# A change to a kernel

A Trainium2 kernel in raw Bass. Each change is traced through the code before it is run; then its result is given, and at the end why.

## The inputs

From the reference program:

~~~python
D_MODEL = 1024
BATCH = 1
SEQ = 128
DEPTH = 2
DEC_BATCH = 1
DEC_SEQ = 512
PAST_LEN = 128
GRID_W = 64
Q_BLOCK = 128
EPS = 1e-6
ROPE_THETA = 10000.0
N_MLA = (DEPTH + 1) // 2
N_GQA = DEPTH // 2
MLA_HEADS = 16
MLA_NOPE = 64
MLA_ROPE = 32
MLA_V = 64
Q_LORA = 384
KV_LORA = 256
KV_DIM = KV_LORA + MLA_ROPE
MLA_SCALE = 1.0 / math.sqrt(MLA_NOPE + MLA_ROPE)
GQA_HEADS = 16
GQA_KV_HEADS = 4
GQA_GROUP = GQA_HEADS // GQA_KV_HEADS
GQA_HEAD_DIM = 64
GQA_SCALE = 1.0 / math.sqrt(GQA_HEAD_DIM)
N_GROUPS = 4
EXPERTS_PER_GROUP = 4
N_EXPERTS = N_GROUPS * EXPERTS_PER_GROUP
TOP_K = 2
EXPERT_FF = 256
kernel_name = "hybrid_mla_gqa_hmoe_diffusion_step"
_drawn_inputs = setup_inputs
def setup_inputs(seed: int = 0) -> dict:
    key = jax.random.key(seed)
    ks = iter(jax.random.split(key, 40))
    f32 = jnp.float32
    D = D_MODEL
    def nrm(shape, scale):
        return scale * jax.random.normal(next(ks), shape, f32)
    def gain(shape):
        return 1.0 + 0.05 * jax.random.normal(next(ks), shape, f32)
    return {
        "x_prompt": nrm((BATCH, SEQ, D), 1.0),
        "x_sample": nrm((DEC_BATCH, DEC_SEQ, D), 1.0),
        "cache_mla": nrm((DEC_BATCH, N_MLA, PAST_LEN, KV_DIM), 1.0),
        "cache_gqa": nrm((DEC_BATCH, N_GQA, PAST_LEN, 2, GQA_KV_HEADS, GQA_HEAD_DIM), 1.0),
        "c": nrm((DEC_BATCH, D), 1.0),
        "c_ctx": nrm((D,), 1.0),
        "ada_w": nrm((DEPTH, D, 6 * D), 0.5 * D ** -0.5),
        "ada_b": nrm((DEPTH, 6 * D), 0.01),
        "norm_mix": gain((DEPTH, D)),
        "norm_ffn": gain((DEPTH, D)),
        "mla_w_dq": nrm((N_MLA, D, Q_LORA), D ** -0.5),
        "mla_q_norm": gain((N_MLA, Q_LORA)),
        "mla_w_uq": nrm((N_MLA, Q_LORA, MLA_HEADS * (MLA_NOPE + MLA_ROPE)), Q_LORA ** -0.5),
        "mla_w_dkv": nrm((N_MLA, D, KV_DIM), D ** -0.5),
        "mla_kv_norm": gain((N_MLA, KV_LORA)),
        "mla_w_uk": nrm((N_MLA, KV_LORA, MLA_HEADS, MLA_NOPE), KV_LORA ** -0.5),
        "mla_w_uv": nrm((N_MLA, KV_LORA, MLA_HEADS, MLA_V), KV_LORA ** -0.5),
        "mla_w_o": nrm((N_MLA, MLA_HEADS * MLA_V, D), (MLA_HEADS * MLA_V) ** -0.5),
        "gqa_w_qkv": nrm((N_GQA, D, (GQA_HEADS + 2 * GQA_KV_HEADS) * GQA_HEAD_DIM), D ** -0.5),
        "gqa_q_norm": gain((N_GQA, GQA_HEAD_DIM)),
        "gqa_k_norm": gain((N_GQA, GQA_HEAD_DIM)),
        "gqa_w_o": nrm((N_GQA, GQA_HEADS * GQA_HEAD_DIM, D), (GQA_HEADS * GQA_HEAD_DIM) ** -0.5),
        "moe_w_group": nrm((DEPTH, D, N_GROUPS), D ** -0.5),
        "moe_b_group": nrm((DEPTH, N_GROUPS), 0.01),
        "moe_w_expert": nrm((DEPTH, D, N_EXPERTS), D ** -0.5),
        "moe_b_expert": nrm((DEPTH, N_EXPERTS), 0.01),
        "moe_w_gate": nrm((DEPTH, N_EXPERTS, D, EXPERT_FF), D ** -0.5),
        "moe_w_up": nrm((DEPTH, N_EXPERTS, D, EXPERT_FF), D ** -0.5),
        "moe_w_down": nrm((DEPTH, N_EXPERTS, EXPERT_FF, D), EXPERT_FF ** -0.5),
        "final_norm": gain((D,)),
    }
def setup_inputs(seed=0):
    import zlib
    import numpy as np
    out = dict(_drawn_inputs(seed))
    spreads = {}
    factors = {'cache_mla': 4.451,
     'cache_gqa': 5.08,
     'ada_b': 3.662,
     'mla_q_norm': 8.0,
     'gqa_q_norm': 8.0,
     'moe_b_group': 5.744,
     'moe_b_expert': 8.0}
    for name, (base, spread) in spreads.items():
        noise = np.random.default_rng([zlib.crc32(name.encode()), seed]).standard_normal(out[name].shape)
        drawn = base * np.exp(spread * noise) if base else spread * noise
        out[name] = __import__('jax').numpy.asarray(drawn.astype(out[name].dtype))
    for name, factor in factors.items():
        out[name] = (out[name] * factor).astype(out[name].dtype)
    return out
~~~

## The kernel

This version passes the check below. Parts that the changes do not touch are left out, as marked.

~~~python
from contextlib import ExitStack
import numpy as np
import concourse.bass as bass
from concourse import mybir
F32 = mybir.dt.float32
I32 = mybir.dt.int32
ALU = mybir.AluOpType
ACT = mybir.ActivationFunctionType
AX = mybir.AxisListType
ds = bass.ds
P = 128
D = 1024
KD = D // P
NTILE = 5
LAT = NTILE - 1
# ... lines 16 to 19 left out
HEADS = 16
NOPE, ROPE, VD = 64, 32, 64
# ... lines 22 to 25 left out
NG, EPG = 4, 4
NE = NG * EPG
NR = NG + NE
# ... lines 29 to 31 left out
SLOT_TILES = (PAIRS - NE) // P + NE
GRID_W = 64
BANK = 512
SLOT = 4096
NSLOT = 4
ADA_ITEMS = 12
PARTS = ((0, 2), (2, 5), (5, 6))
PART_ENDS = (4, 10, 12)
NQ, NK = HEADS * HD, KVH * HD
SCALE = (QD ** -0.5, HD ** -0.5)
ROUNDS = (SLOT_TILES - 2) // 2
LOOPED = 2 * ROUNDS
MASKED = -3.0e38
C_ID, C_ONE, C_TRI, C_CM = 0, P, 2 * P, 3 * P
C_SM = C_CM + LAT * ROPE
C_CG = C_SM + LAT * ROPE
C_SG = C_CG + LAT * HD
# ... lines 49 to 55 stand in the diff
def bmid(ap, n):
    return ap.unsqueeze(1).broadcast_to([ap.shape[0], n, ap.shape[1]])
def blast(ap, n):
    return ap.unsqueeze(2).broadcast_to([ap.shape[0], ap.shape[1], n])
def split(ap, a):
    return ap.rearrange("p (a b) -> p a b", a=a)
A_HEADS = HEADS * KEYS + NKEYT * D + 3 * TOK
# ... lines 63 to 66 left out
R_FREE = R_W + 2 * NTILE
R_M = R_FREE + NTILE * (NG + NE + NG + NE + 2 * EPG + 4 + NG + 2 * EPG + 2 * NE)
MATRICES = (("dq", "dkv", "uk", "uv", "uq0", "uq1", "wo0", "wo1"), ("qkv0", "qkv1", "qkv2", "gwo0", "gwo1"))
def program(nc, ctx, A, O):
    def sb(name, cols, dt=F32):
        return ctx.enter_context(nc.sbuf_tensor(name, [P, cols], dt))
# ... lines 73 to 75 left out
    def S(name, layer=None):
        key = name if layer is None else f"{name}_{layer}"
        if key not in sems:
            sems[key] = ctx.enter_context(nc.semaphore(key))
        return sems[key]
    const = sb("const", C_END)
    X = sb("X", NTILE * D)
# ... lines 83 to 91 left out
    ring = sb("ring", NSLOT * SLOT)
    ssq, rstd, st = sb("ssq", NTILE), sb("rstd", NTILE), sb("st", 2 * NTILE)
    hst, hsum, hinv = sb("hst", HEADS), sb("hsum", HEADS), sb("hinv", HEADS)
    pst = sb("pst", 3 * (HEADS + KVH))
    arena = sb("arena", ARENA)
    expert, slot_i = sb("expert", SLOT_TILES, I32), sb("slot_i", 2 * NTILE, I32)
    rounds = sb("rounds", 2, I32)
    ps = ctx.enter_context(nc.psum_tensor("ps", [P, 8 * BANK], F32))
# ... lines 100 to 102 left out
    ident, ones, tri = const[:, C_ID:C_ID + P], const[:, C_ONE:C_ONE + P], const[:, C_TRI:C_TRI + P]
    def bank(b, n=BANK, at=0):
        return ps[:, b * BANK + at:b * BANK + at + n]
# ... lines 106 to 120 left out
    e_junk, e_r = ar(11 * D, D), ar(12 * D, 1600)
# ... lines 122 to 124 left out
    w_pair = e_r[:, R_W:R_W + 2 * NTILE]
    ffn_junk = ar(18432, D)
    mod_raw = (ar(9 * D, 2 * BANK), ar(19632, 2 * BANK))
    xn = [lambda t, o=o: ar(o + (t % 2) * D, D) for o in (0, 9728)]
    hT = [lambda t, o=o: ar(o + (2 + t % 2) * D, D) for o in (0, 9728)]
    def pbuf(h, n):
        return Pb[:, (h % 2) * LKEYS:(h % 2) * LKEYS + n]
    def ptbuf(h, n):
        return PT[:, (h % 2) * LKEYS:(h % 2) * LKEYS + n]
    def spair(h, n):
        return ps[:, (h % 2) * 2 * BANK:(h % 2) * 2 * BANK + n]
    def scores(h, keys):
        return split(spair(h, 2 * BANK), 2)[:, :, 0:keys // 2] if keys > P else split(spair(h, keys), 1)
    def oT_block(h):
        b = h // 2
        return ps[64 * (h % 2):64 * (h % 2) + 64, 6 * BANK + b * P:6 * BANK + (b + 1) * P]
    place, uses, order = {}, [0] * NSLOT, []
    def item(name):
        s = len(order) % NSLOT
        uses[s] += 1
        place[name] = (s, 32 * uses[s], len(order))
        order.append(name)
    def use_of(n):
        kind, l, t = order[n]
# ... lines 149 to 152 left out
        return S("ring_used"), sum(x[0] not in ("gu", "dn", "ada") for x in order[:n + 1])
    ada_first = ([(0, n) for n in range(PART_ENDS[1])], [(1, n) for n in range(PART_ENDS[0], PART_ENDS[1])])
    ada_ranks = [[(l, n) for n in range(PART_ENDS[1], PART_ENDS[2])] for l in range(2)]
    ada_routing = ([(1, n) for n in range(PART_ENDS[0])], [])
    for l in range(2):
        for a in ada_first[l]:
            item(("ada", *a))
        for n in MATRICES[l]:
# ... lines 161 to 175 stand in the diff
    def wait_landed(pe, name, more=0, less=0):
        s, v, _ = place[name]
        pe.wait_ge(S(f"ring_landed{s}"), more + (v - less))
    def rounds_needed(eng, l):
        eng.wait_ge(S("routed", l), 1)
        return eng.value_load(rounds[0:1, 0:1], min_val=1, max_val=ROUNDS)
# ... lines 182 to 186 left out
    for n in (*MATRICES[0], *MATRICES[1]):
        cols_of.setdefault(n, (BANK, BANK * int(n[-1]) if n[-1].isdigit() else 0))
    first_inputs = [(vecb[0:VB_END, :], A["vec_b"]), (const[:], A["const"])]
    inputs = [(X[:, 0:D], A["x_prompt"][0]), (split(X[:, D:], LAT), A["x_sample"][0].rearrange("(t p) n -> p t n", p=P)),
# ... lines 191 to 194 left out
    for l in range(2):
        inputs.append((rbias[:, l * NR:l * NR + NG], A["moe_b_group"][l:l + 1, :].broadcast_to([P, NG])))
        inputs.append((rbias[:, l * NR + NG:(l + 1) * NR], A["moe_b_expert"][l:l + 1, :].broadcast_to([P, NE])))
    block = ctx.enter_context(nc.Block())
    @block.sync
    def _(sp):
        def free(n, R=None):
            if n < NSLOT:
                return
            kind, l, t = order[n - NSLOT]
            if kind not in ("gu", "dn"):
                sp.wait_ge(*use_of(n - NSLOT))
                return
            sp.wait_ge(S("gu_done" if kind == "gu" else "y_done", l), R * 2 + (t - LOOPED + 1))
            sp.nop().then_inc(S("slots_used"), 1)
            with sp.Fori(0, ROUNDS) as i:
                with sp.If(i >= R):
                    sp.nop().then_inc(S(f"ring_landed{n % NSLOT}"), 32)
        def load(name, src, cols, off, R=None):
            s, _, n = place[name]
            free(n, R)
# ... lines 216 to 219 left out
            sp.dma_start(w[:, 0:ha], src[:, 0:ha, off:off + cols]).then_inc(S(f"ring_landed{s}"), 16)
            sp.dma_start(w[:, ha:kk], src[:, ha:kk, off:off + cols]).then_inc(S(f"ring_landed{s}"), 16)
        def load_gu(l, t, e):
            s = place[("gu", l, t)][0]
            w = split(ring[:, s * SLOT:(s + 1) * SLOT], KD)
            for m, name in enumerate(("moe_w_gate", "moe_w_up")):
                src = A[name][l][ds(e, 1)].rearrange("e (k p) n -> p (e k) n", p=P)
                sp.dma_start(w[:, :, m * FF:(m + 1) * FF], src).then_inc(S(f"ring_landed{s}"), 16)
        def load_dn(l, t, e):
            s = place[("dn", l, t)][0]
            w = split(ring[:, s * SLOT:s * SLOT + 2 * D], 2)
            src = A["moe_w_down"][l][ds(e, 1)].rearrange("e (k p) n -> p (e k) n", p=P)
            for k in range(2):
                sp.dma_start(w[:, k:k + 1], src[:, k:k + 1]).then_inc(S(f"ring_landed{s}"), 16)
        def load_rows(l, t, u, used=None):
            if used is not None:
                sp.wait_ge(S("xs_used", l), used)
            sp.dma_start(e_xs[:, (u % 2) * D:(u % 2 + 1) * D], slots[ds(t * P, P), :]).then_inc(S(f"xs_landed{u % 2}", l), 16)
        def expert_of(t):
            return sp.value_load(expert[0:1, ds(t, 1)], min_val=0, max_val=NE - 1)
# ... lines 240 to 258 stand in the diff
            load_rows(l, 1, 1)
            e = expert_of(0)
            sp.wait_ge(S("ada_made"), 2 * ADA_ITEMS if l else ADA_ITEMS + PART_ENDS[0])
            load_gu(l, 0, e)
            def turn(t, u, before=None):
                e, e_next = expert_of(t), expert_of(t + 1)
                if u:
                    sp.wait_ge(S("gu_done", l), t)
# ... lines 267 to 269 left out
                if u >= 2:
                    sp.wait_ge(S("y_done", l), t - 1 if before is None else before)
# ... lines 272 to 274 left out
            with sp.Fori(1, ROUNDS) as i:
                with sp.If(i < R):
                    for u in range(2):
                        turn(i * 2 + u, u + 2)
            before = sp.value_load(rounds[0:1, 1:2], min_val=1, max_val=LOOPED - 1)
            for t in range(LOOPED, SLOT_TILES - 1):
                turn(R * 2 + (t - LOOPED), t, before if t == LOOPED else R * 2 + (t - LOOPED - 1))
# ... lines 282 to 288 stand in the diff
            sp.dma_start(dst, e_h[:, t * D:(t + 1) * D]).then_inc(S("results_stored"), 16)
        sp.wait_ge(S("results_stored"), 16 * NTILE)
    @block.gpsimd
    def _(pool):
        pool.memset(zeros[:], 0.0).then_inc(S("zero_made"), 1)
        pool.wait_ge(S("zero_made"), 1)
        pool.wait_ge(S("ada_made"), PART_ENDS[1])
        for t in range(SLOT_TILES):
            pool.dma_start(split_rows(slots[t * P:(t + 1) * P, :]), bmid(zeros[:], KD)).then_inc(S("table_zeroed"), 16)
# ... lines 298 to 300 left out
        nc.gpsimd.tensor_copy(split(m_kT[64:96, :], HEADS), bmid(m_krT[64:96, :], HEADS)).then_inc(S("rope_keys"), 1)
# ... lines 302 to 319 left out
    def _(act):
# ... lines 321 to 326 left out
        def square(t, junk):
            act.activation(junk, xt(t), ACT.Square, accum_out=ssq[:, t:t + 1]).then_inc(S("squared"), 1)
# ... lines 329 to 333 left out
        def mod_out(items):
            for l, n in items:
                g = ADA_ITEMS * l + n
                act.wait_ge(S("ada_made"), g + 1)
                if g >= 2:
                    act.wait_ge(S(f"mod_raw_out{n % 2}"), 16 * (g // 2))
                raw = mod_raw[g >= PART_ENDS[1]][0:2, (n % 2) * BANK:(n % 2 + 1) * BANK]
                act.activation(raw, bank(4 + n % 2)[0:2, :], ACT.Copy).then_inc(S("ada_out"), 1)
                act.wait_ge(S("ada_out"), g + 1)
                half = slice((n % 2) * BANK, (n % 2 + 1) * BANK)
                act.dma_start(modraw[l][n // 2, :, half], raw).then_inc(S(f"mod_raw_out{n % 2}"), 16)
# ... lines 345 to 360 left out
        def scale(l, t):
            if t == 0:
                act.wait_ge(S("weighted"), l + 1)
            act.wait_ge(S(f"gathered{t % 2}", l), 32 * (t // 2 + 1))
            a = e_g[:, 2 * (t % 2) * D:(2 * (t % 2) + 1) * D]
            act.activation(a, a, ACT.Copy, scale=w_pair[:, t:t + 1]).then_inc(S("scaled"), 1)
        def heads(l, it, keys, before_end=None):
            past = tiles_before(l, it)
# ... lines 369 to 380 stand in the diff
                    before_end()
            out(1)
        def early_squares(l):
            act.wait_ge(S("mix_out"), tiles_before(l, LAT))
            for t in range(LAT):
                square(t, ffn_junk)
        def experts(l):
# ... lines 388 to 394 left out
            root(f"ffn{l}", 0, LAT)
            def hT_out(t):
# ... lines 397 to 399 left out
                act.activation(e_hT[:, (t % 2) * D:(t % 2 + 1) * D], ps[:, 0:D], ACT.Copy).then_inc(S("hT_out", l), 1)
            hT_out(0)
            act.wait_ge(S("mix_out"), tiles_before(l, NTILE))
            square(LAT, ffn_junk)
            root(f"ffn{l}", LAT, NTILE, 1)
            for t in range(1, NTILE):
                hT_out(t)
            mod_out(ada_ranks[l])
            act.wait_ge(S("shifted", l), 1)
            act.activation(r_ex, r_sh, ACT.Exp).then_inc(S("r_exp", l), 1)
            mod_out(ada_routing[l])
# ... lines 411 to 415 left out
            def sil(t, u):
                act.wait_ge(S("gu_done", l), t + 1)
                act.activation(e_sil[:, (u % 2) * FF:(u % 2 + 1) * FF], bank(2 + u % 2, FF), ACT.Silu).then_inc(S("sil_ready", l), 1)
            def y_out(t, u, r, last=False):
# ... lines 420 to 422 left out
                act.activation(y, ps[:, 6 * BANK:8 * BANK], ACT.Copy).then_inc(S("y_out", l), 1)
# ... lines 424 to 429 left out
            R = rounds_needed(act, l)
            sil(0, 0)
            with act.Fori(0, ROUNDS) as i:
                with act.If(i < R):
                    for u in range(2):
                        sil(i * 2 + (u + 1), u + 1)
                        y_out(i * 2 + u, u, i)
            for k in range(SLOT_TILES - LOOPED):
                if k + 1 < SLOT_TILES - LOOPED:
# ... lines 439 to 447 stand in the diff
            act.wait_ge(S("turned", 0), t + 2)
            if t >= 0:
                for m in range(3):
                    act.activation(m_qlT[:, m * TOK + t * P:m * TOK + (t + 1) * P], bank(4, P, m * P), ACT.Identity,
                                   scale=colb[:, VB_QN + m:VB_QN + m + 1])
# ... lines 453 to 459 stand in the diff
        for v in range(2):
            rows_in(gate_rows[:, v * D:(v + 1) * D], 0, 2, v, S("gates_a", 0))
        turned_m(-1)
        for t in range(NTILE):
            act.wait_ge(S("projected", 0), t + 1)
            act.activation(m_junk[:, 0:QL], bank(2, QL), ACT.Square, accum_out=pst[:, 0:1])
            act.activation(m_junk[:, QL:QL + KVL], bank(3, KVL), ACT.Square, accum_out=pst[:, 1:2]).then_inc(S("proj_squared", 0), 1)
# ... lines 467 to 475 left out
        for m in range(HEADS // 2):
            act.wait_ge(S("k_made"), m + 1)
            act.activation(m_kT[0:64, 2 * m * KEYS:(2 * m + 1) * KEYS], spair(m, KEYS)[0:64], ACT.Copy).then_inc(S("k_even"), 1)
        for j in range(0, NKEYT, 2):
            act.wait_ge(S("v_made"), j + 1)
            act.activation(m_V[:, j * D:(j + 1) * D], ps[:, 4 * BANK:6 * BANK], ACT.Copy).then_inc(S("v_even"), 1)
        act.wait_ge(S("rope_keys"), 1)
        def ql(it):
            act.activation(split(qls, 3), split(m_qlT, 3)[:, :, ds(it * P, P)], ACT.Copy).then_inc(S("ql_ready"), 1)
        def q_stage(it):
            act.wait_ge(S("q_made"), it + 1)
            act.activation(split(q_tok, 4), split(ps[:, 0:4 * BANK], 4)[:, :, 0:4 * QD], ACT.Copy, scale=SCALE[0])\
                .then_inc(S("q_out"), 1)
            act.wait_ge(S("q_turned"), it + 1)
            act.activation(qT[0:QD, 0:D], ps[0:QD, 0:D], ACT.Copy).then_inc(S("q_ready", 0), 1)
# ... lines 491 to 494 left out
        with act.Fori(0, LAT - 1) as i:
            heads(0, i + 1, LKEYS, lambda: ql(i + 2))
            q_stage(i + 2)
        heads(0, LAT, LKEYS, lambda: early_squares(0))
# ... lines 499 to 528 left out
        for t in range(NTILE):
# ... lines 530 to 534 left out
            act.activation(g_V[:, j * NK:(j + 1) * NK], bank(4, NK, NK), ACT.Copy).then_inc(S("proj_out", 1), 1)
# ... lines 536 to 547 left out
        def q_stage_g(it):
            act.activation(split(qT[:, 0:D], 8), split(g_qT, 8)[:, :, ds(it * P, P)], ACT.Copy).then_inc(S("q_ready", 1), 1)
# ... lines 550 to 568 left out
    def _(dve):
        def settle():
            dve.drain()
        dve.wait_ge(S("cols_turned"), 1)
        nc.vector.tensor_copy(colb[:], bank(7, VB_END)).then_inc(S("cols_ready"), 1)
        def modulation(l, part):
# ... lines 575 to 578 left out
            nc.vector.tensor_tensor(m, m, mod_vec[0:rows, 0:P], ALU.add)
            settle()
            nc.vector.scalar_tensor_tensor(m, m, mod_vec[0:rows, 2 * P:2 * P + 1], mod_vec[0:rows, P:2 * P],
                                           ALU.add, ALU.mult).then_inc(S("mod_ready"), 1)
            if part == 0:
                dve.wait_ge(S("mod_turned"), l + 1)
                nc.vector.tensor_copy(modc[:, 2 * MODV * l:2 * MODV * (l + 1)], bank(6, 2 * MODV)).then_inc(S("mod_cols"), 1)
                settle()
        def row_stats(name, a, b, batch=0):
            phase, first = STATS[name]
            dve.wait_ge(S("squared"), NTILE * phase + b)
            nc.vector.tensor_scalar(st[:, a:b], ssq[:, a:b], 1.0 / D, EPS, ALU.mult, ALU.add).then_inc(S("mean"), 1)
            dve.wait_ge(S("root"), first + batch + 1)
            nc.vector.reciprocal(rstd[:, a:b], st[:, NTILE + a:NTILE + b])
            settle()
# ... lines 594 to 597 left out
        def mod_cols(l, t):
# ... lines 599 to 602 left out
            for k in range(KD):
                at = 2 * MODV * l + KD * v + k
                last = nc.vector.tensor_scalar(hT[l](t)[:, k * P:(k + 1) * P], ps[:, k * P:(k + 1) * P],
                                               modc[:, at + MODV:at + MODV + 1], modc[:, at:at + 1], ALU.mult, ALU.add)
            last.then_inc(S("hT_ready", l), 1)
        def rope(out0, out1, cs, sn):
            nc.vector.tensor_tensor(out0, cs[..., 0], sn[..., 1], ALU.subtract)
            return nc.vector.tensor_tensor(out1, sn[..., 0], cs[..., 1], ALU.add)
        def residual(l, it, kind):
            dve.wait_ge(S("mixed"), tiles_before(l, it) + 1)
            mix = ps[:, 6 * BANK:8 * BANK]
            nc.vector.tensor_tensor(mix, mix, gate_rows[:, kind * D:(kind + 1) * D], ALU.mult)
            settle()
# ... lines 616 to 622 stand in the diff
                    dve.wait_ge(S("scored"), past * HEADS + h + 1)
                    nc.vector.tensor_reduce(hst[:, h:h + 1], scores(h, keys), AX.XY, ALU.max, negate=True)\
                        .then_inc(S("max_ready"), 1)
                if 0 <= h - 1 < HEADS:
                    j = h - 1
                    dve.wait_ge(S("exp_ready"), past * HEADS + j + 1)
                    nc.vector.reciprocal(hinv[:, j:j + 1], hsum[:, j:j + 1])
# ... lines 630 to 641 stand in the diff
            dve.wait_ge(S("proj_squared", 0), t + 1)
            nc.vector.tensor_scalar(pst[:, 2:3], pst[:, 0:1], 1.0 / QL, EPS, ALU.mult, ALU.add)
            nc.vector.tensor_scalar(pst[:, 3:4], pst[:, 1:2], 1.0 / KVL, EPS, ALU.mult, ALU.add).then_inc(S("proj_mean", 0), 1)
            dve.wait_ge(S("proj_root", 0), t + 1)
            nc.vector.reciprocal(pst[:, 6:8], pst[:, 4:6])
            settle()
# ... lines 648 to 651 left out
            nc.vector.tensor_scalar(m_ql[:, (t % 2) * QL:(t % 2 + 1) * QL], bank(2, QL), pst[:, 6:7], None, ALU.mult)
            nc.vector.scalar_tensor_tensor(key[:, 0:KVL], bank(3, KVL), pst[:, 7:8], kvn_row[:], ALU.mult, ALU.mult)
            pe_ = bank(3, ROPE, KVL)
            if t == 0:
                nc.vector.tensor_copy(key[:, KVL:KV], pe_).then_inc(S("proj_out", 0), 1)
            else:
                cs, sn = m_rope[:, 0:ROPE], m_rope[:, ROPE:2 * ROPE]
                at = (t - 1) * ROPE
                nc.vector.tensor_tensor(cs, pe_, const[:, C_CM + at:C_CM + at + ROPE], ALU.mult)
                nc.vector.tensor_tensor(sn, pe_, const[:, C_SM + at:C_SM + at + ROPE], ALU.mult)
                settle()
                out = split(key[:, KVL:KV], ROPE // 2)
                rope(out[..., 0], out[..., 1], split(cs, ROPE // 2), split(sn, ROPE // 2)).then_inc(S("proj_out", 0), 1)
            settle()
        def post_g(t):
            W = NQ + NK
            qk = g_qk[:, (t % 2) * W:(t % 2 + 1) * W]
            heads_ = HEADS + KVH
            dve.wait_ge(S("proj_out", 1), t + 1)
            nc.vector.tensor_tensor(g_a, qk, qk, ALU.mult)
            settle()
            nc.vector.tensor_reduce(pst[:, 0:20], split(g_a, heads_), AX.X, ALU.add)
            settle()
            nc.vector.tensor_scalar(pst[:, 20:40], pst[:, 0:20], 1.0 / HD, EPS, ALU.mult, ALU.add).then_inc(S("proj_mean", 1), 1)
            dve.wait_ge(S("proj_root", 1), t + 1)
            nc.vector.reciprocal(pst[:, 0:20], pst[:, 40:60])
            settle()
            nc.vector.tensor_tensor(split(qk, heads_), split(qk, heads_), blast(pst[:, 0:20], HD), ALU.mult)
            settle()
            nc.vector.tensor_tensor(split(qk[:, 0:NQ], HEADS), split(qk[:, 0:NQ], HEADS), bmid(qkn_row[:, 0:HD], HEADS), ALU.mult)
# ... lines 682 to 711 left out
        for j in range(1, NKEYT, 2):
            dve.wait_ge(S("v_made"), j + 1)
            nc.vector.tensor_copy(m_V[:, j * D:(j + 1) * D], ps[:, 6 * BANK:8 * BANK]).then_inc(S("v_odd"), 1)
        dve.wait_ge(S("gates_a", 0), 32)
        dve.wait_ge(S("rope_keys"), 1)
        def q_stage(it):
            if not isinstance(it, int) or it:
                dve.wait_ge(S("q_out"), it + 1)
                pe_ = split(q_tok, HEADS)[:, :, NOPE:QD]
                cos = const[:, ds(it * ROPE + (C_CM - ROPE), ROPE)]
                sin = const[:, ds(it * ROPE + (C_SM - ROPE), ROPE)]
                nc.vector.tensor_tensor(split(q_cos, HEADS), pe_, bmid(cos, HEADS), ALU.mult)
                nc.vector.tensor_tensor(split(q_sin, HEADS), pe_, bmid(sin, HEADS), ALU.mult)
                settle()
                out = pe_.rearrange("p h (r two) -> p h r two", two=2)
                cs = q_cos.rearrange("p (h r two) -> p h r two", h=HEADS, two=2)
                sn = q_sin.rearrange("p (h r two) -> p h r two", h=HEADS, two=2)
                rope(out[..., 0], out[..., 1], cs, sn).then_inc(S("q_roped"), 1)
            dve.wait_ge(S("q_turned"), it + 1)
            nc.vector.tensor_copy(qT[0:QD, D:2 * D], ps[0:QD, D:2 * D]).then_inc(S("q_ready", 0), 1)
        def attend(l, stage):
# ... lines 733 to 736 left out
            with dve.Fori(1, LAT) as i:
# ... lines 738 to 740 left out
        def routing(l):
            r4 = const[:, C_R4:C_R4 + NG]
            n = [R_FREE]
            def new(cols):
                n[0] += cols
                return e_r[:, n[0] - cols:n[0]]
            def op(ins):
                settle()
                return ins
            T5 = NTILE
            lg, le = new(T5 * NG), new(T5 * NE)
# ... lines 752 to 763 stand in the diff
            dve.wait_ge(S("logits", l), T5)
            lo = split(bank(2, T5 * 32), T5)
            nc.vector.tensor_tensor(split(lg, T5), lo[:, :, 0:NG], bmid(rbias[:, l * NR:l * NR + NG], T5), ALU.add)
            op(nc.vector.tensor_tensor(split(le, T5), lo[:, :, NG:NR], bmid(rbias[:, l * NR + NG:(l + 1) * NR], T5), ALU.add))
            def first_max(oh, v, m):
                op(nc.vector.tensor_reduce(m, split(v, T5), AX.X, ALU.max))
                op(nc.vector.tensor_tensor(split(sc4, T5), split(v, T5), blast(m, NG), ALU.is_equal))
                op(nc.vector.tensor_tensor(split(sc4, T5), split(sc4, T5), bmid(r4, T5), ALU.mult))
                op(nc.vector.tensor_reduce(mx, split(sc4, T5), AX.X, ALU.max))
                op(nc.vector.tensor_tensor(split(oh, T5), split(sc4, T5), blast(mx, NG), ALU.is_equal))
            first_max(og, lg, gm)
            nc.vector.tensor_tensor(split(sh[:, 0:T5 * NG], T5), split(lg, T5), blast(gm, NG), ALU.subtract)
            op(nc.vector.tensor_tensor(t80.rearrange("p (x j) -> p x j", j=EPG), le.rearrange("p (x j) -> p x j", j=EPG),
                                       blast(og, EPG), ALU.mult))
            op(nc.vector.tensor_reduce(split(ein, T5), t80.rearrange("p (t g j) -> p t j g", t=T5, g=NG), AX.X, ALU.add))
            first_max(o1, ein, m1)
            op(nc.vector.scalar_tensor_tensor(e2, o1, MASKED, ein, ALU.mult, ALU.add))
            first_max(o2, e2, m2)
            nc.vector.tensor_tensor(sh[:, T5 * NG:], m2, m1, ALU.subtract).then_inc(S("shifted", l), 1)
            for oh, m in ((o1, M1), (o2, M2)):
                for g in range(NG):
# ... lines 785 to 803 stand in the diff
                op(nc.vector.tensor_tensor(dst[:, k:NE], src[:, k:NE], src[:, 0:NE - k], ALU.add))
                src = dst
            nc.vector.tensor_tensor(split(te, SLOT_TILES), blast(const[:, C_TI:C_TI + SLOT_TILES], NE), bmid(c2, SLOT_TILES),
                                    ALU.is_ge)
            op(nc.vector.tensor_tensor(cs, c2, nt, ALU.subtract))
# ... lines 809 to 815 stand in the diff
            settle()
            nc.vector.tensor_reduce(sl[:, 0], split(M1, T5), AX.X, ALU.add)
            nc.vector.tensor_reduce(sl[:, 1], split(M2, T5), AX.X, ALU.add)
            nc.vector.tensor_reduce(rnd, need, AX.X, ALU.add)
            op(nc.vector.tensor_scalar(te1, te1, float(NE - 1), None, ALU.min))
            nc.vector.tensor_copy(slot_i[:], place_)
            nc.vector.tensor_copy(rounds[:, 0:1], rnd)
            nc.vector.tensor_scalar(rounds[:, 1:2], rnd, 2.0, -1.0, ALU.mult, ALU.add)
            nc.vector.tensor_copy(expert[:], te1).then_inc(S("routed", l), 1)
            dve.wait_ge(S("r_exp", l), 1)
            op(nc.vector.tensor_reduce(den, split(ex[:, 0:T5 * NG], T5), AX.X, ALU.add))
            op(nc.vector.scalar_tensor_tensor(den, ex[:, T5 * NG:], 1.0, den, ALU.add, ALU.mult))
            op(nc.vector.reciprocal(w_pair[:, 0:T5], den))
            op(nc.vector.tensor_tensor(w_pair[:, T5:], w_pair[:, 0:T5], ex[:, T5 * NG:], ALU.mult)).then_inc(S("weighted"), 1)
            settle()
        def experts(l):
            row_stats(f"ffn{l}", 0, LAT)
            dve.wait_ge(S("rows_e", l), 16 * 4)
            dve.wait_ge(S("pv_done"), tiles_before(l, NTILE) * HEADS)
            for t in range(NTILE):
                if t == LAT:
                    residual(l, LAT, 1)
                    row_stats(f"ffn{l}", LAT, NTILE, 1)
# ... lines 839 to 841 left out
                settle()
                nc.vector.tensor_tensor(h, h, e_row[:, (2 * v + 1) * D:(2 * v + 2) * D], ALU.add).then_inc(S("h_ready", l), 1)
# ... lines 844 to 847 left out
            def xsT(t, u):
                dve.wait_ge(S("xs_used", l), t + 1)
                nc.vector.tensor_copy(e_xsT[:, (u % 2) * D:(u % 2 + 1) * D], ps[:, 0:D]).then_inc(S("xsT_ready", l), 1)
            def hid(t, u):
                dve.wait_ge(S("sil_ready", l), t + 1)
                c = slice((u % 2) * FF, (u % 2 + 1) * FF)
                nc.vector.tensor_tensor(e_hid[:, c], bank(2 + u % 2, FF, FF), e_sil[:, c], ALU.mult).then_inc(S("hid_ready", l), 1)
            def hidT(t, u):
                dve.wait_ge(S("hid_turned", l), t + 1)
                nc.vector.tensor_copy(e_hidT[:, (u % 2) * FF:(u % 2 + 1) * FF], bank(4, FF)).then_inc(S("hidT_ready", l), 1)
# ... lines 858 to 860 left out
            R = rounds_needed(dve, l)
# ... lines 862 to 873 left out
        def combine(l, t):
# ... lines 875 to 883 left out
            nc.vector.tensor_tensor(xt(t), xt(t), a, ALU.add).then_inc(S("combined", l), 1)
# ... lines 885 to 903 left out
    def _(pe):
        mm = nc.tensor.matmul
# ... lines 906 to 908 left out
        turn(bank(7, VB_END), vecb[0:VB_END, :], VB_END).then_inc(S("cols_turned"), 1)
# ... lines 910 to 919 left out
        def turn_mods(l):
            pe.wait_ge(S("mod_ready"), 3 * l + 1)
            turn(bank(6, 2 * MODV), modt[0:2 * MODV, :], 2 * MODV).then_inc(S("mod_turned"), 1)
# ... lines 923 to 947 left out
        def heads(l, it, keys, score_of, v_of, last_mix=None):
            past = tiles_before(l, it)
# ... lines 950 to 952 left out
            for n in range(HEADS + 3):
                if n == 2 and last_mix:
                    last_mix()
                if n < HEADS:
                    if n >= 2:
                        pe.wait_ge(S("exp_ready"), g + n - 1)
# ... lines 959 to 963 left out
                if 0 <= n - 2 < HEADS:
                    h = n - 2
                    pe.wait_ge(S("p_ready"), g + h + 1)
                    if h:
                        pe.wait_ge(S("pt_ready"), g + h)
                    for j in range(keys // P):
                        last = turn(ps[:, 4 * BANK + j * P:4 * BANK + (j + 1) * P], pbuf(h, keys)[:, j * P:(j + 1) * P])
                    last.then_inc(S("p_turned"), 1)
                if n >= 3:
                    h = n - 3
                    pe.wait_ge(S("pt_ready"), g + h + 1)
                    if h == 0 and not (isinstance(past, int) and past == 0):
                        pe.wait_ge(S("mix_out"), past)
# ... lines 977 to 979 left out
                    last.then_inc(S("pv_done"), 1)
# ... lines 981 to 1001 left out
        def used(n):
            pe.drain().then_inc(S("ring_used"), n)
# ... lines 1004 to 1007 left out
        def turn_keys_m(t):
# ... lines 1009 to 1017 left out
            turn(ps[0:ROPE, 5 * BANK + 2 * P:5 * BANK + 3 * P], key[:, KVL:KV]).then_inc(S("turned", 0), 1)
# ... lines 1019 to 1032 left out
        def projection(l, parts, turn_keys, out_sem):
            turn_tile(l, 0)
            pe.wait_ge(S("ada_out"), ADA_ITEMS * l + PART_ENDS[1])
# ... lines 1036 to 1049 left out
        for m in range(HEADS // 2):
# ... lines 1051 to 1053 left out
            for c, n in ((0, BANK), (BANK, KEYS - BANK)):
                for k in range(2):
                    last = mm(spair(m, KEYS)[:, c:c + n], w[:, k, m * P:(m + 1) * P], m_ckvT[:, k * KEYS + c:k * KEYS + c + n],
                              start=k == 0, stop=k == 1)
            last.then_inc(S("k_made"), 1)
        used(1)
# ... lines 1060 to 1062 left out
        for j in range(NKEYT):
            if j >= 2:
                pe.wait_ge(S("v_odd" if j % 2 else "v_even"), j // 2)
            for n in range(2):
                for k in range(2):
                    last = mm(bank(4 + 2 * (j % 2) + n), m_ckvT[:, k * KEYS + j * P:k * KEYS + (j + 1) * P],
                              w[:, k, n * BANK:(n + 1) * BANK], start=k == 0, stop=k == 1)
            last.then_inc(S("v_made"), 1)
        used(1)
        pe.wait_ge(S("k_even"), HEADS // 2)
        pe.wait_ge(S("k_odd"), HEADS // 2)
# ... lines 1074 to 1078 left out
        def make_q(it):
            pe.wait_ge(S("ql_ready"), it + 1)
            for b in range(4):
                w = split(slot_of((f"uq{b // 2}", 0, 0), 3 * 768), 3)
                for k in range(3):
                    last = mm(bank(b, 4 * QD), qls[:, k * P:(k + 1) * P], w[:, k, (b % 2) * 4 * QD:(b % 2 + 1) * 4 * QD],
                              start=k == 0, stop=k == 2)
            last.then_inc(S("q_made"), 1)
        def turn_q(it):
            pe.wait_ge(S("q_out"), it + 1)
            if not isinstance(it, int) or it:
                pe.wait_ge(S("q_roped"), it)
            for h in range(HEADS):
                last = turn(ps[0:QD, h * P:(h + 1) * P], q_tok[:, h * QD:(h + 1) * QD])
            last.then_inc(S("q_turned"), 1)
            pe.wait_ge(S("q_ready", 0), it * 2 + 2)
# ... lines 1095 to 1104 stand in the diff
                if t:
                    pe.wait_ge(S("hT_out", l), t)
                for k in range(KD):
                    last = turn(ps[:, k * P:(k + 1) * P], e_h[:, t * D + k * P:t * D + (k + 1) * P])
                last.then_inc(S("h_turned", l), 1)
            turn_h(0)
            pe.wait_ge(S("router_landed", l), 32)
            for t in range(NTILE):
                if t + 1 < NTILE:
                    turn_h(t + 1)
                pe.wait_ge(S("hT_out", l), t + 1)
                for k in range(KD):
                    last = mm(bank(2, NR, t * 32), e_hT[:, (t % 2) * D + k * P:(t % 2) * D + (k + 1) * P], rw[:, k * NR:(k + 1) * NR],
                              start=k == 0, stop=k == KD - 1)
                last.then_inc(S("logits", l), 1)
# ... lines 1120 to 1131 stand in the diff
                for k in range(KD):
                    last = turn(ps[:, k * P:(k + 1) * P], e_xs[:, (u % 2) * D + k * P:(u % 2) * D + (k + 1) * P])
                last.then_inc(S("xs_used", l), 1)
            def gate_up(t, u, more=0, less=0):
                pe.wait_ge(S("xsT_ready", l), t + 1)
                wait_landed(pe, ("gu", l, u), more, less)
                w = split(slot_of(("gu", l, u), SLOT), KD)
                for k in range(KD):
                    last = mm(bank(2 + u % 2), e_xsT[:, (u % 2) * D + k * P:(u % 2) * D + (k + 1) * P], w[:, k],
                              start=k == 0, stop=k == KD - 1)
                last.then_inc(S("gu_done", l), 1)
            def turn_hid(t, u):
                pe.wait_ge(S("hid_ready", l), t + 1)
                for k in range(2):
                    last = turn(bank(4, P, k * P), e_hid[:, (u % 2) * FF + k * P:(u % 2) * FF + (k + 1) * P])
                last.then_inc(S("hid_turned", l), 1)
            def down(t, u, more=0, less=0):
# ... lines 1149 to 1152 left out
                for n in range(2):
                    for k in range(2):
                        last = mm(bank(6 + n), e_hidT[:, (u % 2) * FF + k * P:(u % 2) * FF + (k + 1) * P],
                                  w[:, k, n * BANK:(n + 1) * BANK], start=k == 0, stop=k == 1)
# ... lines 1157 to 1160 left out
            with pe.Fori(0, ROUNDS) as i:
                with pe.If(i < R):
# ... lines 1163 to 1167 left out
            for u in range(LOOPED, SLOT_TILES):
                k = u - LOOPED
                turn_hid(R * 2 + k, u)
                if u + 1 < SLOT_TILES:
                    gate_up(R * 2 + (k + 1), u + 1, R * 32, ROUNDS * 32)
                if u + 2 < SLOT_TILES:
# ... lines 1174 to 1180 stand in the diff
        def score_g(h):
            half = slice(64 * (h % 2), 64 * (h % 2) + 64)
            return qT[half, (h // 2) * P:(h // 2 + 1) * P], g_kT[half, (h // 4) * KEYS:(h // 4 + 1) * KEYS]
        attend(1, lambda it: None, lambda it: pe.wait_ge(S("q_ready", 1), it + 1), score_g,
               lambda h, j: g_V[:, j * NK + (h // 4) * HD:j * NK + (h // 4 + 1) * HD])
        used(2)
        experts(1)
def constants():
    c = np.zeros((P, C_END), np.float32)
    c[:, C_ID:C_ID + P] = np.eye(P)
    c[:, C_ONE:C_ONE + P] = 1.0
    c[:, C_TRI:C_TRI + P] = np.triu(np.ones((P, P)), 1)
    t = np.arange(LAT * P)
    row, col = (t // GRID_W).astype(np.float32), (t % GRID_W).astype(np.float32)
    for dim, at_c, at_s in ((ROPE, C_CM, C_SM), (HD, C_CG, C_SG)):
        axis = dim // 2
        inv = np.power(np.float32(10000.0), -np.arange(0, axis, 2, dtype=np.float32) / np.float32(axis)).astype(np.float32)
        ang = np.concatenate([row[:, None] * inv, col[:, None] * inv], axis=1)
        for f, at in ((np.cos, at_c), (np.sin, at_s)):
            v = np.repeat(f(ang).astype(np.float32), 2, axis=1).reshape(LAT, P, dim)
            c[:, at:at + LAT * dim] = v.transpose(1, 0, 2).reshape(P, LAT * dim)
# ... lines 1202 to 1207 stand in the diff
    from concourse.bass_utils import run_bass_kernel_spmd
    a = {n: np.ascontiguousarray(np.asarray(x)) for n, x in inputs.items()}
    small = ("c", "c_ctx", "ada_b", "norm_mix", "norm_ffn", "mla_q_norm")
    lay = {n: x for n, x in a.items() if n not in small}
    one, no = np.ones((KD, P), np.float32), np.zeros((KD, 1), np.float32)
    rows = []
    for l in range(2):
        gain = {1: a["norm_mix"][l].reshape(KD, P), 4: a["norm_ffn"][l].reshape(KD, P)}
        for c in range(6):
            bias = a["ada_b"][l].reshape(6, KD, P)[c]
            rows += [np.concatenate([bias, gain.get(c, one), no + (c in gain)], axis=1)] * 2
    lay["vec_m"] = np.ascontiguousarray(np.concatenate(rows))
    lay["vec_b"] = np.concatenate([a["c_ctx"].reshape(-1, P), a["c"].reshape(-1, P), a["mla_q_norm"].reshape(-1, P)])
    lay["mla_w_uk"] = a["mla_w_uk"].reshape(KVL, HEADS * NOPE)
    lay["mla_w_uv"] = a["mla_w_uv"].reshape(KVL, HEADS * VD)
    lay["const"] = constants()
    nc = bacc.Bacc("TRN2", target_bir_lowering=False, num_devices=1)
    A = {n: nc.dram_tensor(f"in_{n}", x.shape, mybir.dt.from_np(x.dtype), kind="ExternalInput").ap() for n, x in lay.items()}
    shapes = ((1, P, D), (1, LAT * P, D), (1, 1, P, KV), (1, 1, P, 2, KVH, HD))
# ... lines 1227 to 1231 left out
~~~

## The check

Each version is built for the chip and then run in the instruction-level simulator with its race detector on. The run must end, and the outputs must be finite and agree with the reference within bounds. A version can fail by a data race, a semaphore race, a deadlock, NaN or inf, wrong values, a read of memory that it has not written, or a refusal by the build. The simulator fills memory that was never written with NaN and refuses most reads of bytes that still belong to an earlier tile.

## Change 1, to the kernel above

~~~diff
--- before.py
+++ after.py
@@ -49,7 +49,8 @@
 C_R4 = C_SG + LAT * HD
 C_TI = C_R4 + NG
 C_RND = C_TI + SLOT_TILES
-C_END = C_RND + ROUNDS
+C_OV = C_RND + ROUNDS
+C_END = C_OV + NTILE
 MODV = 2 * KD
 STATS = {"mix0": (0, 0), "ffn0": (1, 1), "mix1": (2, 3), "ffn1": (3, 4), "end": (4, 6)}
 VB_COND, VB_QN, VB_END = 0, 16, 19
@@ -161,15 +162,11 @@
             item((n, l, 0))
         for a in ada_ranks[l] + ada_routing[l]:
             item(("ada", *a))
-        for n in range(-len(order) % NSLOT):
-            item(("pad", l, n))
         item(("gu", l, 0))
         for t in range(SLOT_TILES):
             if t + 1 < SLOT_TILES:
                 item(("gu", l, t + 1))
             item(("dn", l, t))
-        for n in range(-len(order) % NSLOT if l == 0 else 0):
-            item(("pad", 2 + l, n))
     def slot_of(name, cols):
         s = place[name][0]
         return ring[:, s * SLOT:s * SLOT + cols]
@@ -240,19 +237,12 @@
         def load_ada(items, R=None):
             for l, n in items:
                 load(("ada", l, n), A["ada_w"][l], BANK, n * BANK, R)
-        def pads(l, R=None):
-            for name in order:
-                if name[0] == "pad" and name[1] == l:
-                    s, _, n = place[name]
-                    free(n, R)
-                    sp.nop().then_inc(S(f"ring_landed{s}"), 32)
         R = None
         for l in range(2):
             load_ada(ada_first[l], R)
             for n in MATRICES[l]:
                 load((n, l, 0), rows_of[n.rstrip("012")], *cols_of[n])
             load_ada(ada_ranks[l] + ada_routing[l])
-            pads(l)
             R = rounds_needed(sp, l)
             sp.wait_ge(S("rows_scattered", l), 16 * 2 * NTILE)
             load_rows(l, 0, 0)
@@ -282,7 +272,6 @@
             e = expert_of(R * 2 + (SLOT_TILES - 1 - LOOPED))
             sp.wait_ge(S("y_done", l), R * 2 + (SLOT_TILES - 2 - LOOPED))
             load_dn(l, SLOT_TILES - 1, e)
-            pads(2 + l, R)
         for t in range(NTILE):
             sp.wait_ge(S("y_ready"), t + 1)
             dst = O[0][0] if t == 0 else O[1][0, (t - 1) * P:t * P, :]
@@ -369,12 +358,17 @@
             def out(half):
                 act.wait_ge(S("pv_done"), past * HEADS + (half + 1) * 8)
                 act.activation(oT[:, half * BANK:(half + 1) * BANK], bank(6 + half), ACT.Copy).then_inc(S("oT_ready"), 1)
-            for h in range(HEADS):
-                act.wait_ge(S("max_ready"), past * HEADS + h + 1)
+            for h in range(HEADS + 2):
                 if h >= 2:
-                    act.wait_ge(S("p_turned"), past * HEADS + h - 1)
-                act.activation(split(pbuf(h, keys), 2 if keys > P else 1), scores(h, keys), ACT.Exp, bias=hst[:, h:h + 1],
-                               accum_out=hsum[:, h:h + 1]).then_inc(S("exp_ready"), 1)
+                    j = h - 2
+                    act.wait_ge(S("p_turned"), past * HEADS + j + 1)
+                    if j >= 2:
+                        act.wait_ge(S("pv_done"), past * HEADS + j - 1)
+                    act.activation(ptbuf(j, keys), ps[:, 4 * BANK:4 * BANK + keys], ACT.Copy).then_inc(S("pt_ready"), 1)
+                if h < HEADS:
+                    act.wait_ge(S("max_ready"), past * HEADS + h + 1)
+                    act.activation(split(pbuf(h, keys), 2 if keys > P else 1), scores(h, keys), ACT.Exp, bias=hst[:, h:h + 1],
+                                   accum_out=hsum[:, h:h + 1]).then_inc(S("exp_ready"), 1)
                 if h == 12:
                     out(0)
                 if h == 13 and before_end:
@@ -439,9 +433,12 @@
                     sil(R * 2 + (k + 1), k + 1)
                 y_out(R * 2 + k, k, R + k // 2, k >= SLOT_TILES - LOOPED - 2)
         r_sh, r_ex = e_r[:, R_SH:R_SH + NTILE * (NG + 1)], e_r[:, R_EX:R_EX + NTILE * (NG + 1)]
+        mod_out(ada_first[0][:2])
         act.wait_ge(S("inputs"), 16 * len(inputs))
         for t in range(NTILE):
             square(t, m_junk)
+            if t == 2:
+                mod_out(ada_first[0][2:3])
         root("mix0", 0, NTILE)
         def turned_m(t):
             j = t if t > 0 else 5 if t == 0 else 0
@@ -453,7 +450,7 @@
             act.activation(split(m_ckvT, 2)[:, :, j * P:(j + 1) * P], split(bank(5, 2 * P), 2), ACT.Copy)
             act.activation(m_krT[64:96, j * P:(j + 1) * P], ps[0:ROPE, 5 * BANK + 2 * P:5 * BANK + 3 * P], ACT.Copy)\
                 .then_inc(S("turned_out", 0), 1)
-        mod_out(ada_first[0][:PART_ENDS[0]])
+        mod_out(ada_first[0][3:PART_ENDS[0]])
         mod_part(0, 0)
         mod_out(ada_first[0][PART_ENDS[0]:])
         mod_part(0, 1)
@@ -616,7 +613,7 @@
             nc.vector.tensor_tensor(xt(it), xt(it), mix, ALU.add).then_inc(S("mix_out"), 1)
         def heads(l, it, keys, last_mix=None):
             past = tiles_before(l, it)
-            for h in range(HEADS + 2):
+            for h in range(HEADS + 1):
                 if h == 2 and last_mix:
                     last_mix()
                 if h < HEADS:
@@ -630,12 +627,6 @@
                     settle()
                     nc.vector.tensor_scalar(pbuf(j, keys), pbuf(j, keys), hinv[:, j:j + 1], None, ALU.mult)\
                         .then_inc(S("p_ready"), 1)
-                if h >= 2:
-                    j = h - 2
-                    dve.wait_ge(S("p_turned"), past * HEADS + j + 1)
-                    if j >= 2:
-                        dve.wait_ge(S("pv_done"), past * HEADS + j - 1)
-                    nc.vector.tensor_copy(ptbuf(j, keys), ps[:, 4 * BANK:4 * BANK + keys]).then_inc(S("pt_ready"), 1)
         dve.wait_ge(S("inputs"), 16 * len(inputs))
         row_stats("mix0", 0, NTILE)
         def post_m(t):
@@ -752,12 +743,12 @@
             sc4, t80, ein, e2 = new(T5 * NG), new(T5 * NE), new(T5 * EPG), new(T5 * EPG)
             gm, m1, m2, mx = new(T5), new(T5), new(T5), new(T5)
             og, o1, o2 = new(T5 * NG), new(T5 * EPG), new(T5 * EPG)
-            M1, M2, M = new(T5 * NE), new(T5 * NE), new(T5 * NE)
+            M1, M2, M, before = new(T5 * NE), new(T5 * NE), new(T5 * NE), new(T5 * NE)
             den, gw = new(T5), new(T5)
-            cnt, nt, cs, c2 = new(NE), new(NE), new(NE), new(NE)
+            nt, cs, c2 = new(NE), new(NE), new(NE)
             te, te1 = new(SLOT_TILES * NE), new(SLOT_TILES)
             place_ = new(2 * T5)
-            rank = new(T5 * NE)
+            over = new(T5 * NE)
             need, rnd = new(ROUNDS), new(1)
             assert n[0] <= 1600, n[0]
             sh, ex = e_r[:, R_SH:R_SH + T5 * (NG + 1)], e_r[:, R_EX:R_EX + T5 * (NG + 1)]
@@ -785,19 +776,17 @@
                     nc.vector.tensor_tensor(m.rearrange("p (t g j) -> p t g j", t=T5, g=NG)[:, :, g], split(oh, T5),
                                             blast(split(og, T5)[:, :, g], EPG), ALU.mult)
             settle()
-            nc.vector.tensor_tensor(M, M1, M2, ALU.add).then_inc(S("picked", l), 1)
-            dve.wait_ge(S("ranked", l), 1)
-            op(nc.vector.tensor_copy(rank, bank(3, T5 * NE)))
-            nc.vector.tensor_copy(cnt, bank(3, NE, T5 * NE))
+            nc.vector.tensor_tensor(M, M1, M2, ALU.add)
+            nc.vector.tensor_tensor(before[:, 0:NE], M1[:, 0:NE], M2[:, 0:NE], ALU.add)
             for t in range(1, T5):
                 settle()
-                nc.vector.tensor_tensor(rank[:, t * NE:(t + 1) * NE], rank[:, t * NE:(t + 1) * NE], cnt, ALU.add)
-                settle()
-                nc.vector.tensor_tensor(cnt, cnt, bank(3, NE, (T5 + t) * NE), ALU.add)
-            settle()
-            op(nc.vector.tensor_scalar(nt, cnt, 0.0, None, ALU.is_gt))
-            for k in range(1, NTILE):
-                op(nc.vector.scalar_tensor_tensor(nt, cnt, float(k * P), nt, ALU.is_gt, ALU.add))
+                last = nc.vector.tensor_tensor(before[:, t * NE:(t + 1) * NE], before[:, (t - 1) * NE:t * NE],
+                                               M[:, t * NE:(t + 1) * NE], ALU.add)
+            last.then_inc(S("picked", l), 1)
+            dve.wait_ge(S("ranked", l), 1)
+            nc.vector.tensor_tensor(split(over, NE), blast(bank(3, NE, T5 * NE), T5), bmid(const[:, C_OV:C_OV + T5], NE), ALU.is_gt)
+            op(nc.vector.tensor_reduce(nt, split(over, NE), AX.X, ALU.add))
+            settle()
             src = nt
             for k, dst in ((1, cs), (2, c2), (4, cs), (8, c2)):
                 nc.vector.tensor_copy(dst[:, 0:k], src[:, 0:k])
@@ -809,7 +798,7 @@
             nc.vector.tensor_scalar(need, const[:, C_RND:C_RND + ROUNDS], c2[:, NE - 1:NE], None, ALU.is_lt)
             nc.vector.tensor_reduce(te1, split(te, SLOT_TILES), AX.X, ALU.add)
             op(nc.vector.tensor_scalar(cs, cs, float(P), None, ALU.mult))
-            op(nc.vector.tensor_tensor(split(t80, T5), split(rank, T5), bmid(cs, T5), ALU.add))
+            op(nc.vector.tensor_tensor(split(t80, T5), split(bank(3, T5 * NE), T5), bmid(cs, T5), ALU.add))
             op(nc.vector.tensor_tensor(M1, M1, t80, ALU.mult))
             nc.vector.tensor_tensor(M2, M2, t80, ALU.mult)
             sl = place_.rearrange("p (t c) -> p c t", c=2)
@@ -1095,10 +1084,6 @@
         attend(0, make_q, turn_q, lambda h: (qT[0:QD, h * P:(h + 1) * P], m_kT[0:QD, h * KEYS:(h + 1) * KEYS]),
                lambda h, j: m_V[:, j * D + h * VD:j * D + (h + 1) * VD])
         used(2)
-        def pads(l):
-            n = sum(x[0] == "pad" and x[1] == l for x in order)
-            if n:
-                used(n)
         def experts(l):
             def turn_h(t):
                 pe.wait_ge(S("h_ready", l), t + 1)
@@ -1120,12 +1105,13 @@
             ada(ada_ranks[l])
             pe.wait_ge(S("picked", l), 1)
             M = e_r[:, R_M:R_M + NTILE * NE]
-            mm(bank(3, NTILE * NE), tri, M, start=True, stop=True)
-            mm(bank(3, NTILE * NE, NTILE * NE), ones, M, start=True, stop=True).then_inc(S("ranked", l), 1)
+            before = e_r[:, R_M + NTILE * NE:R_M + 2 * NTILE * NE]
+            mm(bank(3, NTILE * NE), tri, M, start=True, stop=False)
+            mm(bank(3, LAT * NE, NE), ones, before[:, 0:LAT * NE], start=False, stop=True)
+            mm(bank(3, NE, NTILE * NE), ones, before[:, LAT * NE:], start=True, stop=True).then_inc(S("ranked", l), 1)
             ada(ada_routing[l])
             if l == 0:
                 turn_mods(1)
-            pads(l)
             R = rounds_needed(pe, l)
             def turn_rows(t, u, r):
                 pe.wait_ge(S(f"xs_landed{u % 2}", l), r * 16 + 16)
@@ -1174,7 +1160,6 @@
                     turn_rows(R * 2 + (k + 2), u, R + (k // 2 + 1))
                 down(R * 2 + k, u, R * 32, ROUNDS * 32)
         experts(0)
-        pads(2)
         ada(ada_first[1])
         projection(1, (("qkv0", BANK), ("qkv1", BANK), ("qkv2", BANK)), turn_keys_g, S("proj_out", 1))
         pe.wait_ge(S("turned_out", 1), NKEYT)
@@ -1202,6 +1187,7 @@
     c[:, C_R4:C_R4 + NG] = NG - np.arange(NG)
     c[:, C_TI:C_TI + SLOT_TILES] = np.arange(SLOT_TILES)
     c[:, C_RND:C_RND + ROUNDS] = SLOT_TILES - LOOPED + 2 * np.arange(ROUNDS)
+    c[:, C_OV:C_OV + NTILE] = P * np.arange(NTILE)
     return c
 def kernel(**inputs):
     import concourse.bacc as bacc
~~~

### Trace

**Step 1. The diff, hunk by hunk.**
- Constants: `C_OV` adds `NTILE` = 5 columns to `const`.
- Ring order: `pad` items go, so `place` shifts for layer 1.
- `sync`: `pads(l)` and `pads(2 + l, R)` go, with their waits and `ring_landed` increments.
- ACT `heads`: 18 trips; the copy of bank 4 into `ptbuf` and `pt_ready` move here.
- ACT start: `mod_out` for items 0, 1 and 2 moves earlier (banks 4/5, `mod_raw[0]`).
- DVE `heads`: 17 trips, PT copy removed.
- `routing` allocation: `before` and `over` in; `cnt` and `rank` out.
- `routing` body: cumulative `before`, `nt` from `over`, ranks read straight from bank 3.
- PE: `pads` gone; three ranking matmuls instead of two.
- `constants()` fills `C_OV`.

**Step 2. Ring without pads.** `PAIRS` and some lines of `load` are unprinted; 640 rows with top-2 give 1280 pairs, so `SLOT_TILES` = 1264 // 128 + 16 = 25, `ROUNDS` = 11, `LOOPED` = 22. Layer 0 has 10 + 8 + 2 + 4 = 24 items before `gu0`, so slot 0, as before. Its experts take items 24..73; the last four are `dn22` (70, slot 2), `gu24` (71, slot 3), `dn23` (72, slot 0), `dn24` (73, slot 1). Is every slot compensated once for skipped rounds? Items 74..77 are the first four of `ada_first[1]`, loaded with `R`, and `free` sees kinds `dn, gu, dn, dn`, so each of the four slots gets `ROUNDS - R` times 32. `slots_used` still totals four. That closes on `load_ada(ada_first[l], R)`.

**Step 3. Layer 1 slots.** Items 74..79 are ada, 80..84 matrices, 85..86 ada, so `gu0` is 87 in slot 3, over `gwo0` (83); `gu1` is 88, over `gwo1` (84); `dn0` and `gu2` land over ada items 85 and 86. These loads call no `free`. Who protects `gwo0`? `load_gu(l, 0, e)` follows `sp.wait_ge(S("ada_made"), 2 * ADA_ITEMS if l else ...)`. The ada matmuls that reach 24 come on PE after `attend(1)` and `used(2)`, and matmuls complete in program order. In a round, items 1..4 counted from `gu0` touch each slot once whatever the start, so `more` = 32 per round still fits. `used(n)` of the pads leaves together with the pads' terms in `use_of`. No fault here.

**Step 4. PT copy on ACT.** Trip h=0: wait `max_ready` 1, exp(0). h=2: j=0, wait `p_turned` 1, copy, `pt_ready` 1, then exp(2). exp(2) overwrites `pbuf(0)`; the old wait was `p_turned` h-1 = 1, the new one is j+1 = 1. h=12: j=10, wait `pv_done` 9, copy, exp(12), then `out(0)` waits `pv_done` 8. h=17: j=15, `pt_ready` 16, then `out(1)` waits 16. Is there a cycle? PE at n=2 transposes after `p_ready` 1, which of ACT needs exp_ready 1 only; at n=3 it needs `pt_ready` 1, which ACT gives before exp(2). PE at n waits for exp n-2, already issued. None. `ptbuf(0)` of the next tile has no `pv_done` wait for j<2, but ACT has passed `out(1)`, which waits for all 16. ACT may read PSUM and write SBUF. DVE loses only its own waits on the copy.

**Step 5. Early `mod_out`.** Items 0 and 1 wait `ada_made` 1 and 2; item 2 waits `mod_raw_out0` ≥ 16, posted by item 0's store. The PE side and the address of `m_junk` are left out, so whether `m_junk` touches `mod_raw[0]` cannot be read here. The printed lines show no cycle.

**Step 6. Allocation.** `R_M` covers 5 × 96 = 480 columns past `R_FREE`, up to `M`; `before` follows directly, as PE's `R_M + NTILE * NE` expects. The total past `R_FREE` is 1225; `R_W`, from which `R_FREE` is counted, is left out, but `R_FREE` would have to exceed 375 to break the assert. The constants are loaded by the whole `const` DMA.

**Step 7. Ranking matmuls.** `before` for t=0 is M1+M2 and t=1..4 add `M`, with a `settle()` ahead of each addition; `picked` rides on the last. PE: tri gives ranks in columns 0..79 of bank 3; the second matmul, `start=False`, adds column sums of `before` 0..3 to columns 16..79, whose bits the first matmul set; the third starts columns 80..95. The PSUM page of the Trainium skill says that a start clears bits, not data, over the bank; nothing accumulates afterwards, so the values stand. Columns 0..15 never see `stop=True`; the same page says `last_mm` has no observable effect on hardware. Later `bank(3)` writes (`gate_up(1)`) wait on `routed`, which DVE posts after its `t80` read. ada work uses banks 4/5 and `turn_mods` bank 6. Each new DVE instruction takes one PSUM input.

**Step 8. `nt`.** `over` is [P,16,5]: count > 0, 128, 256, 384, 512, summed along the last axis; the same number as the old chain. The values are right if the order holds. The lines:
`nc.vector.tensor_tensor(split(over, NE), blast(...), bmid(...), ALU.is_gt)`
`op(nc.vector.tensor_reduce(nt, split(over, NE), AX.X, ALU.add))`
`settle()`
Does `op` drain before the reduce? Its body is `settle()` then `return ins`, but `ins` is an argument: Python evaluates it, emitting the reduce, before `op` runs its drain. So the queue holds is_gt, reduce, drain, drain. Nothing stands between the writer of `over` and its reader.

**Step 9. Does some other order cover that pair?** There is no semaphore on the is_gt and no instruction between. The VectorE page of the Trainium skill says that a same-engine read after a write is not made safe by the pipeline flush: the tail of a tile just written was read stale with nothing between. The printed routing code drains such pairs: `first_max` wraps each link in `op`, `need` and `rnd` are separated by `settle()`, and `before` has one per trip. The doubled drain after the reduce is where the missing one could have been. The finding: `over` is read while its write is unordered, in both layers.

**Step 10. Neighbouring new code.** `M` and `before[:, 0:NE]` are independent and drained before the loop reads them. `cs` is followed by its `op` drain before `t80`. `t80` reads bank 3, ordered by `ranked`. No second fault.

**Step 11. Weighing.** Ring, attention, matmul and bank lifetimes close. The unordered `over` pair is in straight-line code executed on every run, so a race detector should meet it in layer 0's routing, before any wrong tile count reaches an output. The forecast is a data race on `over`. What remains in doubt is only whether the detector counts two neighbouring Vector instructions as ordered; the drains throughout the kernel speak against that.

Verdict before the run: it fails with a data race (chance of passing: 6 in 100).

### Result

The version failed with a data race.

~~~text
RaceCondition: Single-core race (core 0)
READ(arena) without proper synchronization with prior op WRITE(arena) which is DVE instruction #428, but this READ is only synchronized with DVE instructions through #427.
Prior Instruction I-3097 : DVE TensorTensor wait:S[ranked_0]>=1 out=[dt.float32@arena_set+13481:[[26368, 128], [1, 80]]] in=[dt.float32@ps_set+1616:[[4096, 128], [1, 16], [0, 5]], dt.float32@const_set+1192:[[1197, 128], [0, 16], [1, 5]]] op=AluOpType.is_gt 
Current Instruction I-3098 : DVE TensorReduce out=[dt.float32@arena_set+12998:[[26368, 128], [1, 16]]] in=[dt.float32@arena_set+13481:[[26368, 128], [5, 16], [1, 5]]] op=AluOpType.add axis=AxisListType.X 
~~~

## Trying a fix

Steps 8 and 9 found it: `I-3097`, the `is_gt` into `over` (80 columns, DVE #428), is read by the reduce `I-3098`, which is synchronized only through #427. The repair drains between them; wrapping the writer in `op` does so, and the surplus `settle()` after the reduce goes.

~~~diff
--- before.py
+++ after.py
@@ -785,7 +785,6 @@
             last.then_inc(S("picked", l), 1)
             dve.wait_ge(S("ranked", l), 1)
-            nc.vector.tensor_tensor(split(over, NE), blast(bank(3, NE, T5 * NE), T5), bmid(const[:, C_OV:C_OV + T5], NE), ALU.is_gt)
+            op(nc.vector.tensor_tensor(split(over, NE), blast(bank(3, NE, T5 * NE), T5), bmid(const[:, C_OV:C_OV + T5], NE), ALU.is_gt))
             op(nc.vector.tensor_reduce(nt, split(over, NE), AX.X, ALU.add))
-            settle()
             src = nt
             for k, dst in ((1, cs), (2, c2), (4, cs), (8, c2)):
~~~

The queue becomes `is_gt`, drain, reduce, drain, so `over` is complete before its reader and `nt` before the copies that follow. No semaphore, count or space changes. The first run stopped in layer 0's routing, so the ring without pads, the read of ranks from bank 3 in `t80` and layer 1 had not been exercised to the end. The trace finds them closed on the printed lines; a hidden fault there is the remaining risk. Chance of passing: 86 in 100.

The patched version passed the check.

The run confirms that the drain between the writer of `over` and its reader ends the race, and that no further fault shows to the end of the check; the patched version was not run on a chip. The patch cures the fault and keeps the whole change. The dropped `settle()` was a second drain, though no run tested its removal alone. The printed lines show no other place to mend.

## Why change 1 failed

The VectorE page of the Trainium skill gives the rule: a Vector instruction that reads what the one before it wrote is not ordered after it by the queue alone. The page names a semaphore among the remedies; a drain serves here.

Before the change, a `settle()` stood ahead of the first `is_gt` of the count chain, and each link was wrapped in `op`.

A chip can be harmed: the same page reports stale reads measured on trn2 for such pairs. This exact pair was not run on one; a stale `over` could give wrong tile counts and slots.

The trace in hindsight. Steps 8 and 9 decided it. Step 7 is false in "Each new DVE instruction takes one PSUM input": among the new or changed ones, only the `is_gt` and the `t80` addition do, while the `before` additions and the reduce read the arena. The recounted numbers hold: items 24..73 and 87, 480 and 1225 columns; the message's 13481 - 12998 = 483 equals the distance from `nt` to `over`. Step 5 left `m_junk` open, step 2 took `PAIRS` as 1280, and step 6 lacked the value of `R_FREE`. The patched version keeps all of those lines and passes, so in the simulator the doubts close.

To carry over. When a change leaves a pair of Vector instructions where the second reads the first's output, check that a drain, or a wait that proves the first complete, is emitted between them; a helper such as `op(ins)` drains only after its argument has been emitted, so for such a pair it helps around the writer or around an instruction between the two, not around the reader.
